# A change to a kernel

A Trainium2 kernel in raw Bass. Each change is traced through the code before it is run; then its result is given, and at the end why.

## The inputs

From the reference program:

~~~python
D_MODEL = 1024
BATCH = 1
SEQ = 512
DEPTH = 2
DEC_BATCH = 8
DEC_SEQ = 1
PAST_LEN = 256
PAGE_SIZE = 128
HEAD_DIM = 64
N_HEADS_A = D_MODEL // HEAD_DIM
N_HEADS_B = D_MODEL // HEAD_DIM
N_KV_B = N_HEADS_B // 4
DILATED = ((128, 1), (512, 4), (2048, 16))
N_DIL = len(DILATED)
BLOCK = 128
ROT_DIM = HEAD_DIM // 4
ROPE_THETA = 500000.0
N_GROUPS = 4
EXPERTS_PER_GROUP = 8
N_EXPERTS = N_GROUPS * EXPERTS_PER_GROUP
TOP_K = 2
D_EXPERT = D_MODEL // 4
N_A_LAYERS = DEPTH // 2
N_B_LAYERS = DEPTH - N_A_LAYERS
SB_BIAS_MIN = 2.0
SB_BIAS_MAX = 8.0
RMS_EPS = 1e-6
NEG_INF = -1e30
kernel_name = "yoco_stickbreak_dilated_hmoe_step"
~~~

The reference program's inputs, by name, type and shape:

~~~text
x_prompt: float32 [1, 512, 1024]
x_sample: float32 [8, 1, 1024]
cache_kv_a: float32 [1, 20, 128, 2, 16, 64]
cache_kv_b1: float32 [8, 128, 2, 4, 64]
cache_kv_b2: float32 [8, 256, 2, 4, 64]
cache_kv_b3: float32 [8, 256, 2, 4, 64]
page_table: int32 [8, 2]
g_attn: float32 [2, 1024]
g_ffn: float32 [2, 1024]
w_qkv_a: float32 [1, 1024, 3072]
w_o_a: float32 [1, 1024, 1024]
sb_bias: float32 [1, 16]
g_kv: float32 [1024]
w_kv_b: float32 [1024, 1536]
k_norm_b: float32 [3, 64]
w_q_b: float32 [1, 1024, 3072]
q_norm_b: float32 [1, 3, 64]
w_o_b: float32 [1, 1024, 1024]
w_router_group: float32 [2, 1024, 4]
b_router_group: float32 [2, 4]
w_router_expert: float32 [2, 1024, 32]
b_router_expert: float32 [2, 32]
w_gate: float32 [2, 32, 1024, 256]
w_up: float32 [2, 32, 1024, 256]
w_down: float32 [2, 32, 256, 1024]
~~~

## The kernel

This version passes the check below. Parts that the changes do not touch are left out, as marked.

~~~python
from contextlib import ExitStack, contextmanager
import numpy as np
import concourse.bass as bass
from concourse import mybir
F32 = mybir.dt.float32
I32 = mybir.dt.int32
ALU = mybir.AluOpType
ACT = mybir.ActivationFunctionType
AX_X = mybir.AxisListType.X
ds = bass.ds
D = 1024
SEQ, DEC = 512, 8
TOK = SEQ + DEC
HALF = TOK // 2
TILES = [(t, 128) for t in range(SEQ // 128)] + [(SEQ // 128, DEC)]
NT = len(TILES)
KT = D // 128
HD = 64
NH = D // HD
NPAIR = NH // 2
PAST, PAGE = 256, 128
# ... lines 22 to 26 left out
NDIL = 3
KQ = 5 * HD
NG, NE, EPG = 4, 32, 8
FE = D // 4
CAP = 64
NOVER = 2 * TOK // CAP
# ... lines 33 to 90 left out
        self.sem, self.total, self.n, self.base = sem, 0, 0, 0
    def on(self, eng):
        self.eng = eng
# ... lines 94 to 106 left out
def flat(ap):
    return ap.rearrange("p a b -> p (a b)")
def build(nc, a, outs):
# ... lines 110 to 112 left out
    y_rows = nc.dram_tensor("y_rows", [2 * TOK, D], F32, kind="Internal").ap()
# ... lines 114 to 118 left out
    with ExitStack() as ctx:
        def sb(name, shape, dt=F32, to=ctx):
            return to.enter_context(nc.sbuf_tensor(name, shape, dt))
        live, ended = [[]], []
        def sem(name):
            live[-1].append(nc.alloc_semaphore(name=name))
            return live[-1][-1]
# ... lines 126 to 135 left out
        def bank(b, n=1):
            return ps[:, 512 * b:512 * (b + n)]
        cst = sb("cst", [128, NCONST])
        x = sb("x", [128, NT, D])
        oT = sb("oT", [128, NPAIR, TOK])
        def C(name):
            return cst[:, CONST[name][0]:CONST[name][1]]
        ident, ones = C("ident"), C("ones")
        s_act, s_dve, s_pool = sem("act_steps"), sem("dve_steps"), sem("pool_steps")
        act_do, dve_do, pool_do = Steps(s_act), Steps(s_dve), Steps(s_pool)
        s_const, s_cleared = sem("const_in"), sem("y_rows_cleared")
        s_x = [sem(f"x_in{t}") for t in range(NT)]
        gain_rows = sb("gain_rows", [128, 2, D])
# ... lines 149 to 155 stand in the diff
            s_r.append(sem(f"router_in{layer}"))
            s_wr.append(sem(f"router_scaled{layer}"))
        def load_router(eng, layer):
            eng.dma_start(wr[:, :, 0:NG], a["w_router_group"][layer].rearrange("(p t) n -> p t n", t=KT)).then_inc(s_r[layer], 16)
            eng.dma_start(wr[:, :, NG:], a["w_router_expert"][layer].rearrange("(p t) n -> p t n", t=KT)).then_inc(s_r[layer], 16)
# ... lines 161 to 167 left out
        def keep_busy(n, b):
            for _ in range(n):
                nc.tensor.matmul(bank(b), ident, cst[:, 0:512], start=True, stop=True)
# ... lines 171 to 225 left out
        PIECE = 2 * D
        slots = sb("slots", [128, 12 * PIECE])
        RING = 16
        HOME = (7, 8, 9, 10, 11, 0, 1, 2, 3, 4, 5, 6)
        def home(i):
            return slots[:, PIECE * i:PIECE * i + PIECE]
# ... lines 232 to 238 left out
        def weights_of_layer(layer):
            s_gin.append([nc.alloc_semaphore(name=f"gate_up_in{s}_{layer}") for s in range(6)])
            s_din.append([nc.alloc_semaphore(name=f"down_in{s}_{layer}") for s in range(6)])
# ... lines 242 to 249 left out
        ARENA = 2 * NT * D
        UW = HD + KQ
        WB = ARENA + KT * TOK
# ... lines 253 to 258 left out
        def load_unit(sp, j, g):
            kv = [ds(g * 512 + which * 256 + j * HD, HD) for which in range(2)]
            sp.dma_start(wB[:, g, :, 0:HD], w_kv[:, :, kv[1]]).then_inc(s_unit[g], 16)
            sp.dma_start(wB[:, g, :, HD:2 * HD], w_kv[:, :, kv[0]]).then_inc(s_unit[g], 16)
            sp.dma_start(wB[:, g, :, 2 * HD:], w_q[:, :, ds(g * D + j * 256, 256)]).then_inc(s_unit[g], 16)
# ... lines 264 to 269 stand in the diff
        EARLY_B = (ARENA + KT * TOK) // PIECE
        EARLY_A = DEC * NCH * D // PIECE
# ... lines 272 to 329 left out
                def _(pool):
                    pool_do.on(pool)
                    pool_do(nc.gpsimd.memset(small[:, 0:1], EPS))
                    pool_do(nc.gpsimd.memset(small[:, 1:2], -0.5))
                    for t in range(NT):
                        norm.power(pool, t)
                    pool_do.done()
                @block.vector
                def _(dve):
                    nc.vector.memset(idle[:, :], 0.0).then_inc(s_idle, 1)
                    dve.wait_ge(norm.s_g, 16)
                    for t, rows in TILES:
                        dve.wait_ge(norm.s_rstd, t + 1)
                        if t >= 2:
                            dve.wait_ge(s_tp, t - 1)
                        nc.vector.scalar_tensor_tensor(
                            out=xn[0:rows, t % 2, :], in0=x[0:rows, t, :], scalar=rs[0:rows, t:t + 1],
                            in1=norm.gb[0][0:rows, :], op0=ALU.mult, op1=ALU.mult).then_inc(s_xn, 1)
# ... lines 348 to 371 left out
        LAST = NPAIR - 1
# ... lines 373 to 780 left out
        def moe(layer, norm):
            L = str(layer)
            def lsem(n):
                return sem(f"{n}_{L}")
# ... lines 785 to 787 left out
            with ExitStack() as ph, nc.Block() as block:
                oT_flat = flat(oT)
                xnT = [oT_flat[:, D * w:D * w + D].rearrange("p (k m) -> p k m", k=KT) for w in range(2)]
                xsT = [oT_flat[:, D * (2 + w):D * (3 + w)].rearrange("p (k c) -> p k c", k=KT) for w in range(2)]
                xs = [sb(f"xs{w}_" + L, [2 * CAP, D], to=ph) for w in range(2)]
                ysb = [sb(f"ysb{w}_" + L, [2 * CAP, D], to=ph) for w in range(2)]
# ... lines 794 to 800 stand in the diff
                    return w.rearrange("p (f d) -> p f d", f=2)
                lg = sb("lg" + L, [128, NT, NG + NE], to=ph)
# ... lines 803 to 805 left out
                oh = sb("oh" + L, [128, 3, NT, NE], to=ph)
# ... lines 807 to 810 left out
                place = sb("place" + L, [128, 2 * NT], to=ph)
                at = sb("at" + L, [128, 2 * NT, CAP], to=ph)
                who = sb("who" + L, [128, 2 * NT, 2, 2, NE // 2], to=ph)
# ... lines 814 to 816 left out
                far = sb("far" + L, [128, NE], to=ph)
# ... lines 818 to 820 left out
                owho = sb("owho" + L, [128, 2 * NT, 2, NOVER], to=ph)
                otab = sb("otab" + L, [CAP, 2, NOVER], to=ph)
                turn_mark = sb("turn_mark" + L, [1, 4], to=ph)
                oidx = sb("oidx" + L, [CAP, 2], I32, to=ph)
# ... lines 825 to 830 stand in the diff
                                      "over_counted", "over_base", "over_known"))
                s_lb = lsem("logits_ready")
                s_xz, s_mark = lsem("xs_cleared"), lsem("mark_cleared")
                s_st = {t: lsem(f"xn_stored_from{t}") for t in (0, NT - 2)}
                s_xs = [lsem(f"xs_in{w}") for w in range(2)]
                s_xt = lsem("xs_half_turned")
                s_xe = [lsem(f"xsT_half_ready{w}") for w in range(2)]
                s_gu = [lsem(f"gate_up_done{q}") for q in range(2)]
                s_si = [lsem(f"silu_ready{q}") for q in range(2)]
                s_h = [lsem(f"h_ready{q}") for q in range(2)]
                s_ht = [lsem(f"h_turned{q}") for q in range(2)]
                s_he = [lsem(f"hT_ready{q}") for q in range(2)]
# ... lines 843 to 852 stand in the diff
# ... lines 853 to 865 left out
                def gate_up(pe, gate, up, q, x, sig):
                    for k in range(KT):
                        for lo, wt in ((CAP, gate), (0, up)):
                            last = nc.tensor.matmul(bank(q)[lo:lo + CAP, 0:FE], x[:, k, :], wt[:, k, :],
                                                    start=(k == 0), stop=(k == KT - 1))
                    last.then_inc(sig, 1)
                def turn_h(pe, q, sig, product=False):
                    for f in range(2):
                        out, cols = bank(6 + q)[:, CAP * f:CAP * f + CAP], h[:, q, f:FE:2]
                        if product or f == 0:
                            last = nc.tensor.matmul(out, cols, ident[0:CAP, 0:CAP], start=True, stop=True)
                        else:
                            last = nc.tensor.transpose(out, cols, ident[0:CAP, 0:CAP])
                    last.then_inc(sig, 1)
                def down(pe, wt, q, sig):
# ... lines 881 to 884 left out
                    last.then_inc(sig, 1)
                def silu(q):
                    return nc.scalar.activation(sg[:, q, :], bank(q)[CAP:2 * CAP, 0:FE], ACT.Silu)
                def mul_up(q):
# ... lines 889 to 906 stand in the diff
                        if prologue:
                            prologue()
                        with eng.Fori(0, count) as m:
                            yield m, count
                        if eng is nc.vector:
# ... lines 912 to 917 stand in the diff
                    load_first(sp, layer, range(early, early + 2))
                    for t, rows in TILES:
# ... lines 920 to 930 left out
                    def used(n):
                        e, k = piece(n)
                        if k == 2:
                            sp.wait_ge(s_dn[e % 2], e // 2 + 1)
                        else:
                            sp.wait_ge(s_gu[e % 2], e // 2 + 1)
                    for n in range(RING, PIECES):
                        used(n - RING)
                        load_piece(sp, layer, n, ring[n % RING])
# ... lines 940 to 955 stand in the diff
                        if t >= 2:
                            pe.wait_ge(s_ev, t - 1)
                        dst = bank(2 * (t % 2), 2).rearrange("p (k m) -> p k m", k=KT)
# ... lines 959 to 988 left out
                    def tables(out, picks, values, width):
                        for n, (k, t) in enumerate([(k, t) for k in range(2) for t in range(NT)]):
                            rows, c = TILES[t][1], NT * k + t
                            for q, v in enumerate(values):
                                last = nc.tensor.matmul(out[CAP * q:CAP * q + CAP, 0:width], picks[0:rows, c, :], v(rows, c),
                                                        start=(n == 0), stop=(n == 2 * NT - 1), skip_group_check=True)
                        return last
# ... lines 996 to 1005 left out
                    def experts(v):
                        n, b = v // 2, v % 2
                        pe.wait_ge(s_xe[b], 2 * n + 2)
                        for q in range(2):
                            e = 2 * v + q
# ... lines 1011 to 1020 stand in the diff
                        for q in range(2):
                            e = 2 * v + q
                            pe.wait_ge(s_ye[q], 2 * v + 1)
                            pe.wait_ge(s_he[q], v + 1)
                            pe.wait_ge(s_down_in[e % 6], 16 * (e // 6) + 16)
                            down(pe, down_of(ring[(6 * v + 4 + q) % RING]), q, s_dn[q])
                    for v in range(NE // 2):
                        experts(v)
# ... lines 1029 to 1048 stand in the diff
                def _(act):
                    for t, rows in TILES:
# ... lines 1051 to 1053 left out
                        src = bank(2 * (t % 2), 2).rearrange("p (k m) -> p k m", k=KT)
# ... lines 1055 to 1064 left out
                    def experts(v, n, b, last_pair=False, stored=None):
                        for q in range(2):
                            act.wait_ge(s_gu[q], v + 1)
                            silu(q).then_inc(s_si[q], 1)
                        if not last_pair:
# ... lines 1070 to 1096 stand in the diff
                    V = nc.vector
# ... lines 1098 to 1174 left out
                    dve_do(V.tensor_tensor(ovm[:, :, :], ovb[0:1, 1:NE + 1].unsqueeze(1).to_broadcast([1, NOVER, NE]),
                                           C("iota")[0:1, 0:NOVER].unsqueeze(2).to_broadcast([1, NOVER, NE]), ALU.is_le))
                    dve_do(V.reduce_sum(ovf[:, 0:NOVER], ovm[:, :, :], AX_X))
# ... lines 1178 to 1183 stand in the diff
                        blk = oblk[:, :, :]
# ... lines 1185 to 1199 left out
                        for n, name in enumerate(("gid", "sid")):
                            over_do(V.tensor_tensor(owho[:, :, n, :], blk, C(name).unsqueeze(2).to_broadcast(wide), ALU.mult))
# ... lines 1202 to 1209 stand in the diff
                            dve.wait_ge(s_si[q], v + 1)
                            mul_up(q).then_inc(s_h[q], 1)
                        for q in range(2):
                            dve.wait_ge(s_ht[q], v + 1)
                            copy_hT(q).then_inc(s_he[q], 1)
                        if stored is not None:
# ... lines 1216 to 1239 stand in the diff
                    def rows_of(table, n, i):
                        return bass.IndirectOffsetOnAxis(ap=table[:, n, i:i + 1], axis=0)
                    def gather(v):
                        if v >= 2:
                            pool.wait_ge(s_xt, 2 * (v - 1))
                        pool.indirect_dma_start(out=xs[v % 2][:, :], out_offset=None, in_=xn_rows, in_offset=rows_of(idx, 0, v),
                                                bounds_check=TOK - 1, oob_is_err=False).then_inc(s_xs[v % 2], 16)
                    def scatter(v):
                        for q in range(2):
                            pool.wait_ge(s_ye[q], 2 * v + 3)
                        pool.indirect_dma_start(out=y_rows, out_offset=rows_of(idx, 1, v), in_=ysb[v % 2][:, :], in_offset=None,
                                                bounds_check=2 * TOK - 1, oob_is_err=False).then_inc(s_yo[v % 2], 16)
# ... lines 1252 to 1264 left out
                    for v in range(PAIRS):
                        if v + 2 < PAIRS:
# ... lines 1267 to 1273 stand in the diff
                        pool.wait_ge(o_row, m + 1)
# ... lines 1275 to 1281 stand in the diff
                        pool.indirect_dma_start(out=y_rows, out_offset=bass.IndirectOffsetOnAxis(ap=oidx[:, 1:2], axis=0),
                                                in_=ysb[0][0:CAP, :], in_offset=None,
                                                bounds_check=2 * TOK - 1, oob_is_err=False).then_inc(o_yo, 16)
                        pool.wait_ge(s_mark, 2 * m + 3)
                        pool.wait_ge(o_yo, 16 * m + 16)
                        mark(2).then_inc(o_free, 1)
            last_norm[0] = norm
# ... lines 1289 to 1322 stand in the diff
            NSTEP, NPART, NCHUNK = sum(STEPS), 8, NT
            UQ = UW // 4
            arena, xT = slots[:, 0:ARENA], slots[:, ARENA:WB].rearrange("p (k m) -> p k m", k=KT)
# ... lines 1326 to 1331 left out
            ranges = ((1, 0, n1), (2, n1, n1 + n2), (0, n1 + n2, S1ROWS))
# ... lines 1333 to 1339 stand in the diff
                pT = arena[:, 8192:10240].rearrange("p (i n) -> p i n", i=2)
# ... lines 1341 to 1358 left out
                rp = late[:, ends[1]:ends[2]].rearrange("p (i t h e) -> p i t h e", i=4, t=NT, h=5)
# ... lines 1360 to 1366 stand in the diff
                                            "rstd_out", "rstd_by_residue", "weights_scaled", "proj_done", "proj_copied", "rope_done",
# ... lines 1368 to 1371 left out
                s_tb, s_tbc, s_qk, s_sev, s_m0, s_mr, s_mo, s_mi, s_nr, s_nn, s_ex, s_tp, s_pta, s_ptd, s_pv, s_oc = (
# ... lines 1373 to 1382 stand in the diff
                    if s < 2:
# ... lines 1384 to 1386 left out
                def _(sp):
# ... lines 1388 to 1417 left out
                    def load_past(c, dst):
                        def rows(cache, step):
                            src = a[cache] if step == 1 else a[cache][:, 0:PAST:step]
                            return src.rearrange("b s c h e -> s b c (h e)")[:, :, c, :]
# ... lines 1422 to 1428 stand in the diff
                    sp.dma_start(rs_rows.rearrange("(t p) -> p t", p=128), rs[:, 0:4], allow_slow_non_contiguous=True).then_inc(s_rso, 16)
# ... lines 1430 to 1456 left out
                        sp.wait_ge(s_kvo[g], 80 * NKV)
# ... lines 1458 to 1467 stand in the diff
# ... lines 1468 to 1562 left out
                    def spread_inverse(j, pair):
# ... lines 1564 to 1566 left out
                        for b in range(4):
                            for h in range(2):
# ... lines 1569 to 1582 stand in the diff
                    for c in range(NCHUNK):
                        project(0, 1, c)
                    for j in range(NKV):
# ... lines 1586 to 1650 left out
                        if j == NKV - 1:
# ... lines 1652 to 1661 stand in the diff
                        n = 3 * j + g
                        act.wait_ge(s_rope, n + 1)
                        nc.scalar.activation(tok[:, g, 0:4, 0:HD], tok[:, g, 0:4, HD:2 * HD], ACT.Copy).then_inc(s_kk, 1)
# ... lines 1665 to 1694 left out
                def _(dve):
                    dve_do.on(dve)
# ... lines 1697 to 1708 stand in the diff
                            w = wB[:, g, :, lo:hi]
                            V.tensor_tensor(w, w, gcol[:, i].unsqueeze(2).to_broadcast([128, KT, hi - lo]), ALU.mult).then_inc(s_ws, 1)
# ... lines 1711 to 1796 left out
                    def keep_pair(j, pair):
                        dve.wait_ge(s_pv, NPART * j + 4 * pair + 4)
                        V.tensor_copy(oT[:, 2 * j + pair, 0:SEQ], bank(2)).then_inc(s_oc, 1)
                    def finish_pair(j, pair):
                        dve.wait_ge(s_oc, 2 * j + pair + 1)
# ... lines 1802 to 1810 stand in the diff
                    V.tensor_scalar(gain[:, :, HD:].rearrange("p g (h e) -> p g h e", h=4),
                                    gn[:, 1].unsqueeze(2).to_broadcast([128, NDIL, 4, HD]), HD ** 0.5, None, ALU.mult).then_inc(s_gain, 1)
# ... lines 1813 to 1931 left out
            SLOTS, QROWS = 128 + S1ROWS, NDIL * DEC
# ... lines 1933 to 1954 left out
                def _(sp):
                    for c, dst in ((0, past_k), (1, past_v)):
                        for g, lo, hi in ranges:
                            sp.dma_start(dst[hi - 1:hi, :, 1, :], kv_out[g][1][:, :, c].rearrange("b a h e -> a b (h e)")).then_inc(s_own[c], 16)
                        if c == 0:
                            sp.dma_start(q_tok[:, :], q_rows.rearrange("g b j n -> (g b) (j n)")).then_inc(s_qin, 16)
                    next_norm.load(sp)
                    load_first(sp, 1, range(ARENA // PIECE))
                    sp.wait_ge(s_kt, DEC)
                    load_first(sp, 1, range(ARENA // PIECE, EARLY_B))
# ... lines 1965 to 2112 left out
                def _(pool):
                    pool_do.on(pool)
                    clear_ended()
                    nc.gpsimd.memset(qm[:, :, :, :], 0.0).then_inc(s_qz, 1)
                    for t in range(NT - 1):
                        next_norm.power(pool, t)
                    pool_do.done()
        s_out = sem("y_stored")
        norm_b, norm_ffn1 = Norm([]), Norm([a["g_ffn"][1]])
# ... lines 2122 to 2127 stand in the diff
            moe(1, norm_ffn1)
# ... lines 2129 to 2150 left out
~~~

## The check

Each version is built for the chip and then run in the instruction-level simulator with its race detector on. The run must end, and the outputs must be finite and agree with the reference within bounds. A version can fail by a data race, a semaphore race, a deadlock, NaN or inf, wrong values, a read of memory that it has not written, or a refusal by the build. The simulator fills memory that was never written with NaN and refuses most reads of bytes that still belong to an earlier tile.

## Change 1, to the kernel above

~~~diff
--- before.py
+++ after.py
@@ -149,7 +149,7 @@
         gain_row2, gain_row = gain_rows[:, 0, :], gain_rows[:, 1, :]
         ss, rs = sb("ss", [128, NT]), sb("rs", [128, NT])
         small = sb("small", [128, 2])
-        wts = sb("wts", [128, 2, NT])
+        wts, wts_far = sb("wts", [128, 2, NT]), sb("wts_far", [128, 2, NT])
         wr, rb, r_gain = sb("wr", [128, KT, NG + NE]), sb("rb", [128, NG + NE]), sb("router_gain", [128, KT])
         s_r, s_wr = [], []
         def router_of_layer(layer):
@@ -264,6 +264,21 @@
         def unit_pieces(g):
             lo, hi = WB + g * KT * UW, WB + (g + 1) * KT * UW
             return [3 * NE - RING + HOME.index(i) for i in range(lo // PIECE, -(-hi // PIECE))]
+        yr = slots[:, 0:ARENA].rearrange("p (k n) -> p k n", n=D)
+        y_last, sel_T = flat(oT)[:, 2 * D:3 * D], flat(oT)[:, 3 * D:3 * D + TOK]
+        s_back = []
+        def rows_of_layer(layer):
+            s_back.append([nc.alloc_semaphore(name=f"y_back{t}_{layer}") for t in range(NT)])
+        def rows_back(eng, layer, k):
+            for t, rows in TILES:
+                r0 = TOK * k + 128 * t
+                eng.dma_start(yr[0:rows, 2 * t + k, :], y_rows[r0:r0 + rows, :]).then_inc(s_back[layer][t], 16)
+        def last_pair(t, rows, b, sig):
+            for n in range(2):
+                last = nc.tensor.matmul(bank(b + n)[0:rows, :], sel_T[:, 128 * t:128 * t + rows], y_last[:, 512 * n:512 * n + 512],
+                                        start=True, stop=True)
+            last.then_inc(sig, 1)
+        rows_of_layer(0)
         phA = ExitStack()
         live.append([])
         xnT = sb("xnT_a", [128, KT, TOK], to=phA)
@@ -794,7 +809,10 @@
                 spare = sb("spare" + L, [128, 4, D], to=ph)
                 xn = [spare[:, w, :] for w in range(NT - 2)] + ysb
                 ring = [home(i) for i in HOME] + [flat(spare[:, 0:2]), flat(spare[:, 2:4]), flat(gain_rows), oT_flat[:, 0:2 * D]]
-                over_w = [home(k) for k in range(3)]
+                over_w = [home(5), home(6), ring[12]]
+                over_xT = ring[13][:, 0:D].rearrange("p (k c) -> p k c", k=KT)
+                over_row = ring[13][:, D:2 * D]
+                LAST = NE // 2 - 1
                 def gate_up_of(w):
                     return w.rearrange("p (k f) -> p k f", k=KT)
                 def down_of(w):
@@ -825,6 +843,9 @@
                 sg = sb("sg" + L, [CAP, 2, FE], to=ph)
                 h = sb("h" + L, [CAP, 2, FE], to=ph)
                 hT = sb("hT" + L, [128, 2, 2, CAP], to=ph)
+                sel = sb("sel" + L, [128, NT, 2, CAP], to=ph)
+                kept = sb("kept" + L, [128, 2, 2, NT], to=ph)
+                share = sb("share" + L, [128, 2, NT, 2], to=ph)
                 s_xn, s_tp, s_ev, s_l, s_ex, s_gx, s_oh, s_rk, s_at, s_tab, s_idx, s_nv, s_ob, s_over = (
                     lsem(n) for n in ("xn_ready", "xn_turned", "xnT_ready", "logits_done", "exp_in",
                                       "exp_ready", "onehot_ready", "ranks_done", "places_ready", "tables_done", "rows_known",
@@ -843,10 +864,10 @@
                 s_dn = [lsem(f"down_done{q}") for q in range(2)]
                 s_ye = [lsem(f"y_half_copied{q}") for q in range(2)]
                 s_yo = [lsem(f"y_stored{w}") for w in range(2)]
-                o_in, o_xt, o_xe, o_gu, o_si, o_h, o_ht, o_he, o_dn, o_ye, o_yo, o_at, o_tab, o_row, o_xs, o_free = (
-                    lsem("over_" + n) for n in ("in", "turned", "xsT", "gate_up", "silu", "h", "h_turned", "hT", "down",
-                                                "copied", "stored", "places", "tables", "rows", "xs", "y_free"))
-                s_end = lsem("over_all_stored")
+                o_in, o_dn, o_ye, o_yo, o_row, o_free = (
+                    lsem("over_" + n) for n in ("in", "down", "copied", "stored", "rows", "y_free"))
+                s_end, o_back, o_added = lsem("over_all_stored"), lsem("over_rows_back"), lsem("over_rows_added")
+                s_sel, s_selt = lsem("picks_ready"), lsem("picks_turned")
                 ROUNDS = NE // 4
                 PIECES = 3 * NE
                 HALFK = KT // 2
@@ -889,18 +910,18 @@
                     return nc.vector.tensor_tensor(h[:, q, :], sg[:, q, :], bank(q)[0:CAP, 0:FE], ALU.mult)
                 def copy_hT(q):
                     return nc.vector.tensor_copy(hT[:, q].rearrange("p f c -> p (f c)"), bank(6 + q)[:, 0:2 * CAP])
-                def copy_y_left(w, q):
-                    return nc.scalar.activation(ysb[w][CAP * q:CAP * q + CAP, 0:512], bank(4 + q)[0:CAP, :], ACT.Copy)
-                def copy_y_right(w, q):
-                    return nc.vector.tensor_copy(ysb[w][CAP * q:CAP * q + CAP, 512:D], bank(4 + q)[CAP:2 * CAP, :])
+                def copy_y_left(dst, q):
+                    return nc.scalar.activation(dst[CAP * q:CAP * q + CAP, 0:512], bank(4 + q)[0:CAP, :], ACT.Copy)
+                def copy_y_right(dst, q):
+                    return nc.vector.tensor_copy(dst[CAP * q:CAP * q + CAP, 512:D], bank(4 + q)[CAP:2 * CAP, :])
                 def over_count(eng):
                     eng.wait_ge(s_over, 1)
                     return eng.value_load(over_i[0:1, NOVER:NOVER + 1], min_val=0, max_val=NOVER)
                 def all_stored(eng):
                     for w in range(2):
-                        eng.wait_ge(s_yo[w], 16 * ROUNDS)
+                        eng.wait_ge(s_yo[w], 16 * (ROUNDS - w))
                 @contextmanager
-                def further_blocks(eng, prologue=None, count=None):
+                def further_blocks(eng, prologue=None, count=None, epilogue=None):
                     if count is None:
                         count = over_count(eng)
                     with eng.If(count > 0):
@@ -912,6 +933,8 @@
                             eng.wait_ge(o_free, count + 1)
                             nc.vector.memset(sg[:, 0, 0:1], 0.0).then_inc(s_end, 1)
                             eng.wait_ge(s_end, 1)
+                        if epilogue:
+                            epilogue()
                 @block.sync
                 def _(sp):
                     open_ring(sp, s_ye + [o_dn, o_ye, o_free])
@@ -940,16 +963,25 @@
                     if layer == 0:
                         sp.dma_start(gcol[:, 0], a["g_kv"].rearrange("(p t) -> p t", t=KT)).then_inc(s_gcol, 16)
                         sp.dma_start(gcol[:, 1], a["g_attn"][1].rearrange("(p t) -> p t", t=KT)).then_inc(s_gcol, 16)
-                        for g in range(NDIL):
-                            for n in unit_pieces(g):
-                                used(n)
-                            load_unit(sp, 0, g)
-                    with further_blocks(sp, lambda: all_stored(sp)) as (m, _):
+                        for n in unit_pieces(0):
+                            used(n)
+                        load_unit(sp, 0, 0)
+                    for i in range(ARENA // PIECE):
+                        used(PIECES - RING + HOME.index(i))
+                    all_stored(sp)
+                    rows_back(sp, layer, 0)
+                    def add_far_rows():
+                        sp.wait_ge(s_end, 1)
+                        for i, (k, t) in enumerate([(k, t) for k in range(2) for t in range(NT)]):
+                            r0, rows = TOK * k + 128 * t, TILES[t][1]
+                            if i:
+                                sp.wait_ge(o_added, i)
+                            sp.dma_start(over_row[0:rows, :], y_rows[r0:r0 + rows, :]).then_inc(o_back, 16)
+                    with further_blocks(sp, epilogue=add_far_rows) as (m, _):
                         e = sp.value_load(over_i[0:1, ds(m, 1)], min_val=0, max_val=NE - 1)
                         sp.wait_ge(o_dn, m + 1)
                         for k in range(3):
                             sp.dma_start(over_w[k], weight_rows(layer, e, k)).then_inc(o_in, 16)
-                    all_stored(sp)
                 @block.tensor
                 def _(pe):
                     def turn_x(t, rows):
@@ -1011,10 +1043,16 @@
                             pe.wait_ge(s_gate_up_in[e % 6], 32 * (e // 6) + 32)
                             gate_up(pe, gate_up_of(ring[(6 * v + 2 * q) % RING]), gate_up_of(ring[(6 * v + 2 * q + 1) % RING]), q,
                                     xsT[b][:, :, CAP * q:CAP * q + CAP], s_gu[q])
-                        if v < NE // 2 - 1:
+                        if v < LAST:
                             pe.wait_ge(s_xs[1 - b], 16 * (n + b) + 16)
                             for half in range(2):
                                 turn_half(pe, 1 - b, half, s_xt)
+                        else:
+                            pe.wait_ge(s_sel, 1)
+                            for t, rows in TILES:
+                                last = nc.tensor.transpose(bank(2 + t // 4)[:, 128 * (t % 4):128 * (t % 4) + rows],
+                                                           sel[0:rows, t].rearrange("p q c -> p (q c)"), ident[0:rows, 0:rows])
+                            last.then_inc(s_selt, 1)
                         for q in range(2):
                             pe.wait_ge(s_h[q], v + 1)
                             turn_h(pe, q, s_ht[q])
@@ -1029,20 +1067,20 @@
                     if layer == 0:
                         keep_busy(5, 2)
                     def over_tables():
-                        pe.wait_ge(o_at, 1)
-                        tables(bank(7), at, [lambda rows, c: owho[0:rows, c].rearrange("p s i -> p (s i)")], 2 * NOVER).then_inc(o_tab, 1)
+                        pe.wait_ge(s_at, 3)
+                        tables(bank(7), at, [lambda rows, c: owho[0:rows, c].rearrange("p s i -> p (s i)")], 2 * NOVER).then_inc(s_tab, 1)
                     with further_blocks(pe, over_tables) as (m, _):
                         pe.wait_ge(o_in, 48 * m + 48)
-                        pe.wait_ge(o_xs, 16 * m + 16)
+                        pe.wait_ge(s_xs[0], 16 * m + 16 * ROUNDS + 16)
                         for k in range(KT):
                             last = nc.tensor.matmul(bank(2)[:, CAP * k:CAP * k + CAP], xs[0][0:CAP, k:D:KT], ident[0:CAP, 0:CAP],
                                                     start=True, stop=True)
-                        last.then_inc(o_xt, 1)
-                        pe.wait_ge(o_xe, m + 1)
-                        gate_up(pe, gate_up_of(over_w[0]), gate_up_of(over_w[1]), 0, xsT[0][:, :, 0:CAP], o_gu)
-                        pe.wait_ge(o_h, m + 1)
-                        turn_h(pe, 0, o_ht, product=True)
-                        pe.wait_ge(o_he, m + 1)
+                        last.then_inc(s_xt, 1)
+                        pe.wait_ge(s_xe[0], m + NE // 2 + 1)
+                        gate_up(pe, gate_up_of(over_w[0]), gate_up_of(over_w[1]), 0, over_xT[:, :, 0:CAP], s_gu[0])
+                        pe.wait_ge(s_h[0], m + NE // 2 + 1)
+                        turn_h(pe, 0, s_ht[0], product=True)
+                        pe.wait_ge(s_he[0], m + NE // 2 + 1)
                         pe.wait_ge(o_ye, 2 * m + 1)
                         down(pe, down_of(over_w[2]), 0, o_dn)
                 @block.scalar
@@ -1070,27 +1108,33 @@
                             for half in range(2):
                                 act.wait_ge(s_xt, 2 * v + half + 3)
                                 copy_half(1 - b, half).then_inc(s_xe[1 - b], 1)
+                        else:
+                            act.wait_ge(s_selt, 1)
+                            nc.scalar.activation(sel_T[:, 0:SEQ], bank(2), ACT.Copy)
+                            nc.scalar.activation(sel_T[:, SEQ:TOK], bank(3)[:, 0:DEC], ACT.Copy)
                         if stored is not None:
                             act.wait_ge(s_yo[b], stored)
                         for q in range(2):
                             act.wait_ge(s_dn[q], v + 1)
-                            copy_y_left(b, q).then_inc(s_ye[q], 1)
+                            copy_y_left(y_last if last_pair else ysb[b], q).then_inc(s_ye[q], 1)
                     experts(0, 0, 0)
                     experts(1, 0, 1)
                     experts(2, 1, 0, stored=16)
                     with act.Fori(1, ROUNDS - 1) as i:
                         experts(2 * i + 1, i, 1, stored=16 * i)
                         experts(2 * i + 2, i + 1, 0, stored=16 * i + 16)
-                    experts(NE // 2 - 1, ROUNDS - 1, 1, last_pair=True, stored=16 * (ROUNDS - 1))
+                    experts(NE // 2 - 1, ROUNDS - 1, 1, last_pair=True)
+                    all_stored(act)
+                    rows_back(act, layer, 1)
                     with further_blocks(act) as (m, _):
-                        act.wait_ge(o_xt, m + 1)
-                        nc.scalar.activation(xsT[0][:, :, 0:CAP], bank(2).rearrange("p (k c) -> p k c", k=KT),
-                                             ACT.Copy).then_inc(o_xe, 1)
-                        act.wait_ge(o_gu, m + 1)
-                        silu(0).then_inc(o_si, 1)
+                        act.wait_ge(s_xt, m + NE + 1)
+                        nc.scalar.activation(over_xT[:, :, 0:CAP], bank(2).rearrange("p (k c) -> p k c", k=KT),
+                                             ACT.Copy).then_inc(s_xe[0], 1)
+                        act.wait_ge(s_gu[0], m + NE // 2 + 1)
+                        silu(0).then_inc(s_si[0], 1)
                         act.wait_ge(o_dn, m + 2)
                         act.wait_ge(o_free, m + 1)
-                        copy_y_left(0, 0).then_inc(o_ye, 1)
+                        copy_y_left(ysb[0], 0).then_inc(o_ye, 1)
                 @block.vector
                 def _(dve):
                     dve_do.on(dve)
@@ -1178,6 +1222,22 @@
                     dve_do(V.tensor_scalar(ovf[:, 0:NOVER], ovf[:, 0:NOVER], float(NE - 1), None, ALU.min))
                     dve_do(V.tensor_copy(ovf[:, NOVER:NOVER + 1], ovb[0:1, NE:NE + 1]))
                     V.tensor_copy(over_i[:, :], ovf[:, :]).then_inc(s_over, 1)
+                    fits, others = (flat(kept[:, n]) for n in range(2))
+                    dve_do(V.tensor_scalar(fits, place[:, :], float(CAP), None, ALU.is_lt))
+                    dve_do(V.tensor_tensor(kept[:, 1], oh[:, 0:2, :, NE - 2], oh[:, 0:2, :, NE - 1], ALU.add))
+                    dve_do(V.tensor_scalar(others, others, -1.0, 1.0, ALU.mult, ALU.add))
+                    dve_do(V.tensor_tensor(others, others, fits, ALU.mult))
+                    dve_do(V.tensor_scalar(fits, fits, -1.0, 1.0, ALU.mult, ALU.add))
+                    V.tensor_tensor(wts_far[:, :, :], wts[:, :, :], kept[:, 0], ALU.mult)
+                    dve_do(V.tensor_tensor(share[:, :, :, :], oh[:, 0:2, :, NE - 2:NE], wts[:, :, :].unsqueeze(3).to_broadcast([128, 2, NT, 2]), ALU.mult))
+                    dve_do(V.tensor_tensor(wts[:, :, :], wts[:, :, :], kept[:, 1], ALU.mult))
+                    picks = [sel[:, :, :, :], who[:, :, :, :, :].rearrange("p c q n i -> p (c q n i)").rearrange("p (t q c) -> p t q c", t=NT, q=2)]
+                    for k in range(2):
+                        ins = V.tensor_tensor(picks[k], at[:, NT * k:NT * k + NT, :].unsqueeze(2).to_broadcast([128, NT, 2, CAP]),
+                                              share[:, k].unsqueeze(3).to_broadcast([128, NT, 2, CAP]), ALU.mult)
+                    dve_do(ins)
+                    V.tensor_tensor(picks[0], picks[0], picks[1], ALU.add).then_inc(s_sel, 1)
+                    dve.wait_ge(s_sel, 1)
                     over_do = Steps(lsem("over_steps"))
                     over_do.on(dve)
                     def over_places():
@@ -1202,8 +1262,8 @@
                         over_do(V.tensor_scalar(flat(st[:, 0:2, :]), flat(st[:, 0:2, :]), -float(CAP), float(CAP), ALU.mult, ALU.add))
                         over_do(V.tensor_tensor(place[:, :], place[:, :], flat(st[:, 0:2, :]), ALU.add))
                         V.tensor_tensor(at[:, :, :], C("iota64").unsqueeze(1).to_broadcast([128, 2 * NT, CAP]),
-                                        place[:, :].unsqueeze(2).to_broadcast([128, 2 * NT, CAP]), ALU.is_equal).then_inc(o_at, 1)
-                        dve.wait_ge(o_tab, 1)
+                                        place[:, :].unsqueeze(2).to_broadcast([128, 2 * NT, CAP]), ALU.is_equal).then_inc(s_at, 1)
+                        dve.wait_ge(s_tab, 2)
                         over_do(V.tensor_scalar(flat(otab), bank(7)[0:CAP, 0:2 * NOVER], float(NOROW), None, ALU.add))
                     def experts(v, b, stored=None):
                         for q in range(2):
@@ -1216,24 +1276,31 @@
                             dve.wait_ge(s_yo[b], stored)
                         for q in range(2):
                             dve.wait_ge(s_dn[q], v + 1)
-                            copy_y_right(b, q).then_inc(s_ye[q], 1)
+                            copy_y_right(y_last if v is LAST else ysb[b], q).then_inc(s_ye[q], 1)
                     experts(0, 0)
                     experts(1, 1)
                     experts(2, 0, stored=16)
                     with dve.Fori(1, ROUNDS - 1) as i:
                         experts(2 * i + 1, 1, stored=16 * i)
                         experts(2 * i + 2, 0, stored=16 * i + 16)
-                    experts(NE // 2 - 1, 1, stored=16 * (ROUNDS - 1))
+                    experts(LAST, 1)
                     dve_do.done()
-                    with further_blocks(dve, over_places) as (m, _):
+                    def add_far_rows():
+                        for i, (k, t) in enumerate([(k, t) for k in range(2) for t in range(NT)]):
+                            rows = TILES[t][1]
+                            dve.wait_ge(o_back, 16 * i + 16)
+                            V.scalar_tensor_tensor(out=x[0:rows, t, :], in0=over_row[0:rows, :], scalar=wts_far[0:rows, k, t:t + 1],
+                                                   in1=x[0:rows, t, :], op0=ALU.mult, op1=ALU.add).then_inc(o_added, 1)
+                        dve.wait_ge(o_added, 2 * NT)
+                    with further_blocks(dve, over_places, epilogue=add_far_rows) as (m, _):
                         dve.wait_ge(o_free, m + 1)
                         V.tensor_copy(oidx[:, :].unsqueeze(2), otab[:, :, ds(m, 1)]).then_inc(o_row, 1)
-                        dve.wait_ge(o_si, m + 1)
-                        mul_up(0).then_inc(o_h, 1)
-                        dve.wait_ge(o_ht, m + 1)
-                        copy_hT(0).then_inc(o_he, 1)
+                        dve.wait_ge(s_si[0], m + NE // 2 + 1)
+                        mul_up(0).then_inc(s_h[0], 1)
+                        dve.wait_ge(s_ht[0], m + NE // 2 + 1)
+                        copy_hT(0).then_inc(s_he[0], 1)
                         dve.wait_ge(o_dn, m + 2)
-                        copy_y_right(0, 0).then_inc(o_ye, 1)
+                        copy_y_right(ysb[0], 0).then_inc(o_ye, 1)
                 @block.gpsimd
                 def _(pool):
                     PAIRS = NE // 2
@@ -1267,7 +1334,8 @@
                             gather(v + 2)
                         elif v == PAIRS - 2:
                             count = over_count(pool)
-                        scatter(v)
+                        if v < LAST:
+                            scatter(v)
                     with further_blocks(pool, lambda: all_stored(pool), count) as (m, _):
                         def mark(n):
                             return nc.gpsimd.tensor_tensor(turn_mark[:, n:n + 1], turn_mark[:, 3:4], turn_mark[:, 3:4], ALU.mult)
@@ -1275,7 +1343,7 @@
                         mark(0).then_inc(s_mark, 1)
                         pool.indirect_dma_start(out=xs[0][0:CAP, :], out_offset=None, in_=xn_rows,
                                                 in_offset=bass.IndirectOffsetOnAxis(ap=oidx[:, 0:1], axis=0),
-                                                bounds_check=TOK - 1, oob_is_err=False).then_inc(o_xs, 16)
+                                                bounds_check=TOK - 1, oob_is_err=False).then_inc(s_xs[0], 16)
                         pool.wait_ge(s_mark, 2 * m + 2)
                         pool.wait_ge(o_ye, 2 * m + 3)
                         mark(1).then_inc(s_mark, 1)
@@ -1289,34 +1357,41 @@
             if layer == 0:
                 return
             with ExitStack() as ph, nc.Block() as block:
-                yr = sb("yr" + L, [128, 2 * NT, D], to=ph)
-                s_gt, s_cb = [lsem(f"y_back{k}") for k in range(2 * NT)], lsem("y_added")
-                def rows_back(eng, k):
-                    for t, rows in TILES:
-                        r0 = TOK * k + 128 * t
-                        eng.dma_start(yr[0:rows, 2 * t + k, :], y_rows[r0:r0 + rows, :]).then_inc(s_gt[2 * t + k], 16)
+                s_lp, s_add, s_cb = lsem("last_pair_done"), lsem("y_weighed"), lsem("y_added")
+                s_near = lsem("y_first_added")
+                BANK = (0, 2, 4, 6, 0)
                 @block.sync
                 def _(sp):
-                    rows_back(sp, 0)
                     for t, rows in TILES:
-                        sp.wait_ge(s_cb, 2 * t + 2)
+                        sp.wait_ge(s_cb, t + 1)
                         dst = y_prompt[0, 128 * t:128 * t + 128, :] if t < 4 else y_sample[:, 0, :]
                         sp.dma_start(dst, x[0:rows, t, :]).then_inc(s_out, 16)
                     sp.wait_ge(s_out, 16 * NT)
-                @block.scalar
-                def _(act):
-                    rows_back(act, 1)
+                @block.tensor
+                def _(pe):
+                    for t, rows in TILES:
+                        if t == NT - 1:
+                            pe.wait_ge(s_near, 1)
+                        last_pair(t, rows, BANK[t], s_lp)
+                @block.gpsimd
+                def _(pool):
+                    for t, rows in TILES:
+                        pool.wait_ge(s_back[layer][t], 32)
+                        far = yr[0:rows, 2 * t + 1, :]
+                        nc.gpsimd.scalar_tensor_tensor(out=far, in0=far, scalar=wts[0:rows, 1, t:t + 1], in1=x[0:rows, t, :],
+                                                       op0=ALU.mult, op1=ALU.add).then_inc(s_add, 1)
                 @block.vector
                 def _(dve):
-                    n = 0
+                    V = nc.vector
                     for t, rows in TILES:
-                        for k in range(2):
-                            dve.wait_ge(s_gt[2 * t + k], 16)
-                            nc.vector.scalar_tensor_tensor(out=x[0:rows, t, :], in0=yr[0:rows, 2 * t + k, :],
-                                                           scalar=wts[0:rows, k, t:t + 1], in1=x[0:rows, t, :],
-                                                           op0=ALU.mult, op1=ALU.add).then_inc(s_cb, 1)
-                            n += 1
-                            dve.wait_ge(s_cb, n)
+                        near, far, xt = yr[0:rows, 2 * t, :], yr[0:rows, 2 * t + 1, :], x[0:rows, t, :]
+                        dve.wait_ge(s_back[layer][t], 32)
+                        dve.wait_ge(s_lp, t + 1)
+                        V.scalar_tensor_tensor(out=near, in0=near, scalar=wts[0:rows, 0, t:t + 1], in1=bank(BANK[t], 2)[0:rows, :],
+                                               op0=ALU.mult, op1=ALU.add).then_inc(s_near, 1)
+                        dve.wait_ge(s_near, t + 1)
+                        dve.wait_ge(s_add, t + 1)
+                        V.tensor_tensor(xt, near, far, ALU.add).then_inc(s_cb, 1)
         @scoped
         def layer_b(norm, next_norm):
             STEPS, STEP0 = (4, 2, 2), (0, 4, 6)
@@ -1333,7 +1408,6 @@
             s_past = [sem(f"bs_past_{n}_in") for n in "kv"]
             live.append([])
             with ExitStack() as ph, nc.Block() as block:
-                yr = arena[:, :].rearrange("p (k n) -> p k n", n=D)
                 sc = [arena[:, 0:4096].rearrange("p (h b k) -> p h b k", h=4, b=4),
                       arena[:, 4096:6144].rearrange("p (h b k) -> p h b k", h=4, b=4),
                       arena[:, 6144:8192].rearrange("p (h b k) -> p h b k", h=4, b=4)]
@@ -1360,7 +1434,8 @@
                 gn = late[:, ends[2]:ends[3]].rearrange("p (i g e) -> p i g e", i=2, g=NDIL)
                 gain = late[:, ends[3]:ends[4]].rearrange("p (g n) -> p g n", g=NDIL)
                 junk = flat(sq)[:, 0:D]
-                s_gt = [sem(f"b_y_back{t}") for t in range(NT)]
+                PROD_BANK, TURN_BANK = (0, 2, 6, 4, 2), (4, 2, 6, 4, 2)
+                s_lp = sem("b_last_pair_done")
                 s_kvo = [sem(f"b_kv_stored{g}") for g in range(NDIL)]
                 s_cb, s_xt, s_xc, s_gn, s_gain, s_rso, s_rsi, s_ws, s_proj, s_ev, s_rope, s_kk = (
                     sem("b_" + n) for n in ("y_added", "x_turned", "xT_ready", "head_gains_in", "gain_ready",
@@ -1373,10 +1448,6 @@
                     sem("b_" + n) for n in ("qk_turned", "qk_copied", "scores_done", "scores_read", "near_max", "far_max", "max_out",
                                             "max_in", "far_max_ready", "near_max_ready", "exp_ready", "p_turned", "p_copied_act",
                                             "p_copied_dve", "pv_done", "o_read"))
-                def rows_back(eng, k, some=TILES):
-                    for t, rows in some:
-                        r0 = TOK * k + 128 * t
-                        eng.dma_start(yr[0:rows, 2 * t + k, :], y_rows[r0:r0 + rows, :]).then_inc(s_gt[t], 16)
                 def turned_bank(g, f):
                     return bank(3 if (g, f) == (2, 2) else 6 + f % 2)
                 def p_blocks(s):
@@ -1422,7 +1493,8 @@
                         sp.dma_start(dst[:, :, 0, :], rows("cache_kv_b1", 1)).then_inc(s_past[c], 16)
                         sp.dma_start(dst[0:n1 - 1, :, 1, :], rows("cache_kv_b2", 4)).then_inc(s_past[c], 16)
                         sp.dma_start(dst[n1:n1 + n2 - 1, :, 1, :], rows("cache_kv_b3", 16)).then_inc(s_past[c], 16)
-                    rows_back(sp, 0)
+                    load_unit(sp, 0, 1)
+                    load_unit(sp, 0, 2)
                     sp.dma_start(gn[:, 0], a["k_norm_b"].partition_broadcast(128)).then_inc(s_gn, 16)
                     sp.dma_start(gn[:, 1], a["q_norm_b"][0].partition_broadcast(128)).then_inc(s_gn, 16)
                     sp.wait_ge(norm.s_rstd, NT)
@@ -1458,10 +1530,8 @@
                 @block.tensor
                 def _(pe):
                     def turn_x(t, rows):
-                        pe.wait_ge(s_cb, 2 * t + 2)
-                        if t >= 3:
-                            pe.wait_ge(s_xc, t - 2)
-                        dst = bank(2 + 2 * (t % 3), 2).rearrange("p (k m) -> p k m", k=KT)
+                        pe.wait_ge(s_cb, 3 * t + 3)
+                        dst = bank(TURN_BANK[t], 2).rearrange("p (k m) -> p k m", k=KT)
                         for kt in range(KT):
                             last = nc.tensor.transpose(dst[:, kt, 0:rows], x[0:rows, t, kt:D:KT], ident[0:rows, 0:rows])
                         last.then_inc(s_xt, 1)
@@ -1569,14 +1639,20 @@
                                 last = nc.tensor.matmul(bank(3)[64 * h:64 * h + 64, 128 * b:128 * b + 128],
                                                         inverse[:, pair, b, h:h + 1].to_broadcast([128, HD]), ident, start=True, stop=True)
                         last.then_inc(s_ib, 1)
-                    keep_busy(6, 0)
+                    last_pair(*TILES[0], PROD_BANK[0], s_lp)
+                    last_pair(*TILES[1], PROD_BANK[1], s_lp)
+                    keep_busy(2, 6)
                     turn_x(*TILES[0])
-                    keep_busy(1, 0)
+                    last_pair(*TILES[2], PROD_BANK[2], s_lp)
                     project(0, 0, 0)
                     turn_x(*TILES[1])
+                    pe.wait_ge(s_xc, 1)
+                    last_pair(*TILES[3], PROD_BANK[3], s_lp)
                     turn_x(*TILES[2])
                     project(0, 0, 1)
                     turn_x(*TILES[3])
+                    pe.wait_ge(s_xc, 2)
+                    last_pair(*TILES[4], PROD_BANK[4], s_lp)
                     turn_x(*TILES[4])
                     for c in range(2, NCHUNK):
                         project(0, 0, c)
@@ -1652,10 +1728,9 @@
                             spread_inverse(j, 1)
                 @block.scalar
                 def _(act):
-                    rows_back(act, 1)
                     for t, rows in TILES:
                         act.wait_ge(s_xt, t + 1)
-                        src = bank(2 + 2 * (t % 3), 2).rearrange("p (k m) -> p k m", k=KT)
+                        src = bank(TURN_BANK[t], 2).rearrange("p (k m) -> p k m", k=KT)
                         nc.scalar.activation(xT[:, :, 128 * t:128 * t + rows], src[:, :, 0:rows], ACT.Copy).then_inc(s_xc, 1)
                         norm.square(act, t, junk)
                     def turned(j, g):
@@ -1697,12 +1772,15 @@
                     V = nc.vector
                     dve_do(V.memset(tok[:, :, 4, :], 0.0))
                     def add_back(t, rows):
+                        xt = x[0:rows, t, :]
+                        dve.wait_ge(s_back[0][t], 32)
                         for k in range(2):
-                            dve.wait_ge(s_gt[t], 32)
-                            V.scalar_tensor_tensor(out=x[0:rows, t, :], in0=yr[0:rows, 2 * t + k, :],
-                                                   scalar=wts[0:rows, k, t:t + 1], in1=x[0:rows, t, :],
+                            V.scalar_tensor_tensor(out=xt, in0=yr[0:rows, 2 * t + k, :], scalar=wts[0:rows, k, t:t + 1], in1=xt,
                                                    op0=ALU.mult, op1=ALU.add).then_inc(s_cb, 1)
-                            dve.wait_ge(s_cb, 2 * t + k + 1)
+                            dve.wait_ge(s_cb, 3 * t + k + 1)
+                        dve.wait_ge(s_lp, t + 1)
+                        V.tensor_tensor(xt, xt, bank(PROD_BANK[t], 2)[0:rows, :], ALU.add).then_inc(s_cb, 1)
+                        dve.wait_ge(s_cb, 3 * t + 3)
                     def scale(j, g):
                         dve.wait_ge(s_unit[g], 48 * j + 48)
                         for i, (lo, hi) in enumerate(((0, 2 * HD), (2 * HD, UW))):
@@ -1802,9 +1880,10 @@
                         dve.wait_ge(s_ib, 2 * j + pair + 1)
                         o = oT[:, 2 * j + pair, 0:SEQ]
                         V.tensor_tensor(o, o, bank(3), ALU.mult).then_inc(s_ibc, 1)
+                    add_back(*TILES[0])
                     dve.wait_ge(s_gcol, 32)
                     scale(0, 0)
-                    for t, rows in TILES:
+                    for t, rows in TILES[1:]:
                         add_back(t, rows)
                     dve.wait_ge(s_gn, 32)
                     dve_do(V.tensor_scalar(gain[:, :, 0:HD], gn[:, 0], HD ** 0.5, None, ALU.mult))
@@ -2122,6 +2201,7 @@
         with ExitStack() as phM:
             moe(0, norm)
         router_of_layer(1)
+        rows_of_layer(1)
         with ExitStack() as phB:
             layer_b(norm_b, norm_ffn1)
         with ExitStack() as phM:
~~~

### Trace

1. Hunks in order:
- `wts_far` is added beside `wts`.
- `yr` (slots, 0:ARENA), `y_last` (oT 2D:3D), `sel_T` (oT 3D:3D+TOK), `s_back`, `rows_back` and `last_pair` become shared helpers.
- `over_w` moves to home(5), home(6), ring[12]. `over_xT` and `over_row` lie in ring[13].
- `sel`, `kept`, `share` are added, with `s_sel`, `s_selt`, `o_back`, `o_added`. Overflow steps reuse the main semaphores.
- `all_stored` waits for 16*(ROUNDS - w), and `further_blocks` gains an epilogue.
- Sync: waits for arena pieces, then `rows_back` k=0, then the overflow loop.
- Tensor: the last pair turns `sel` into banks 2 and 3.
- Scalar: copies banks 2 and 3 to `sel_T`, puts left halves in `y_last`, then runs `rows_back` k=1.
- Vector: computes the new weights and picks, writes `y_last`, adds far rows. Pool skips the last scatter.
- Layer 1 ending and `layer_b`: last-pair products in PSUM are added to x. `rows_of_layer(1)` is called.

2. Are the shared regions inside their tensors? `oT` has 8*520 = 4160 floats per partition. `sel_T` ends at 3072+520 = 3592. ARENA = 2*5*1024 = 10240 = five pieces, homes 0..4. Both fit.

3. May `y_last` and `sel_T` overwrite xsT? xsT[0] is 2D:3D and was last read by pair 14. xsT[1] is 3D:4D and is read by pair 15's `gate_up`. ACT writes `sel_T` after `act.wait_ge(s_selt, 1)`, and that increment follows both gate_ups on the tensor queue, where matmuls complete in program order. `y_last` is written after `s_dn[q]` reaches 16. Those writes are ordered.

4. Do the arena read-backs overwrite live weights? For i = 0..4, `HOME.index(i)` is 5..9, so n = 85..89, pieces of pair 14. `used` waits for `s_gu` or `s_dn` to reach 15. ACT issues its half after `s_dn` reached 16. The k=0 and k=1 destinations are different planes of `yr`. No overlap remains.

5. Store counts: Pool now scatters pairs 0..14, eight on w=0 (128) and seven on w=1 (112). `16 * (ROUNDS - w)` gives 128 and 112. The counts match. ACT's last pair no longer writes ysb, so dropping `stored` is consistent.

6. Picks: `who` has 2*NT*2*2*16 = 640 floats per partition, and `picks[1]` needs 5*2*64 = 640. The tables that read `who` were signalled by `s_tab`; the DVE wait for its first value stands in omitted lines. `sel` is [token, t, q, c], so its turn gives (q c) on partitions, matching rows CAP*q of `y_last`. The weights for experts 30 and 31 are removed from `wts` by `kept[:, 1]`, so nothing is counted twice. Whether rows 8..127 of tile 4 in `wts` were written is in omitted lines.

7. PSUM at pair 15, entry: is bank 2 free when `sel` is turned into it? Its previous content is xs of pair 15, turned during pair 14. PE waits `s_xe[b]` for 2*7+2 = 16 at the start of `experts(15)`, so ACT has read both halves. The entry is ordered.

8. PSUM at pair 15, exit: what keeps bank 2 until ACT has read it? ACT runs silu(0), silu(1), `act.wait_ge(s_selt, 1)`, then `nc.scalar.activation(sel_T[:, 0:SEQ], bank(2), ACT.Copy)` and the bank(3) copy. Neither copy increments anything. The next ACT signal is `copy_y_left(...).then_inc(s_ye[q], 1)`.
PE after `s_selt` proceeds as follows:
- wait `s_h[q]` ≥ 16, from DVE `mul_up`, which needs `s_si` = 16, incremented by silu before the copies;
- turn_h into banks 6 and 7;
- wait `s_ye[q]` ≥ 2*15+1 = 31. With one opening increment and two per pair, pairs 0..14 give 1+30 = 31, so pair 15's copies are not included;
- wait `s_he[q]` ≥ 16, from DVE `copy_hT`, which depends on `s_ht` from PE only;
- wait `s_down_in`, a weight DMA;
- down into banks 4 and 5.
Then the loop `for v in range(NE // 2): experts(v)` ends and the next lines are `if layer == 0:` / `keep_busy(5, 2)`.

9. `keep_busy(n, b)` is printed whole: `nc.tensor.matmul(bank(b), ident, cst[:, 0:512], start=True, stop=True)`, with no wait. It writes all 512 columns of bank 2 on all partitions. ACT's read of that bank has no path to PE: every wait in step 8 is met without the copy having finished. Could the old code have had this gap? No: before the change bank 2 was last read by `copy_half` for pair 15, closed by `s_xe`. The new reader is behind that wait, so `keep_busy` now conflicts with it. The Trainium skill's PSUM page says two engines on the same bank and quadrant at once collide, and that order must come from a semaphore. A late copy would also put constants into `sel_T`. This code runs in layer 0 whatever the routing.

10. Overflow weights: `over_w[0]` is home(5), ring index 10, piece 90, read by pair 15's `gate_up`. Sync waits for pieces 85..89, for stores through pair 14, and for `o_dn` ≥ 1. The later ACT test `o_dn` ≥ m+2 shows that first value is the opening increment. Nothing covers pair 15, so a load could overwrite piece 90. It needs count > 0.

11. Overflow rows: ACT's `rows_back` reads `y_rows` while Pool's overflow scatter may write it, with only `all_stored` before both. Zeroed weights protect the value but not the order. This also needs count > 0.

12. `layer_b` banks: PROD (0,2,6,4,2), TURN (4,2,6,4,2). Tile 3's product in bank 4 waits `s_xc` 1, the reader of tile 0's turn in bank 4. Tile 4's product in bank 2 waits `s_xc` 2. Turns wait `s_cb` 3t+3, after DVE read the product. `keep_busy(2, 6)` precedes tile 2's product on the same engine. These are ordered.

13. Layer 1 ending: BANK (0,2,4,6,0). Tile 4 waits `s_near` 1, after tile 0's read of bank 0. Pool's operands are all SBUF. `s_cb` now counts t+1, matching the sync waits.

14. Weighing: the first fault met is the unordered pair on PSUM bank 2 in layer 0, `keep_busy(5, 2)` against ACT's `sel_T` copy. It is in straight code and independent of data. Steps 10 and 11 add races only if an expert overflows. The forecast is that the race detector reports a data race, with wrong values as a less likely first report.

Verdict before the run: it fails with a data race (chance of passing: 7 in 100).

### Result

The version was refused by the build.

~~~text
ValueError: I-11165: Engine Pool is invalid for TensorScalarPtr instruction. Must be DVE. A scalar_tensor_tensor runs only on the Vector engine (DVE), and the compiler refuses the program. Use nc.vector.scalar_tensor_tensor
  line 2208, in build: moe(1, norm_ffn1)
  line 129, in run: stage(*args, **kw)
  line 1376, in moe: @block.gpsimd
  line 1381, in _: nc.gpsimd.scalar_tensor_tensor(out=far, in0=far, scalar=wts[0:rows, 1, t:t + 1], in1=x[0:rows, t, :],
~~~

## Trying a fix

The build refuses `nc.gpsimd.scalar_tensor_tensor` in the ending of `moe(1, norm_ffn1)`: the message admits that instruction on DVE only, and the change moved the second row's weighing to Pool. No other Pool call of that name is printed. Two Pool `tensor_tensor` calls, multiply by a broadcast weight, then add `x`, keep the work on Pool. The add reads the product, so it needs a wait, and `s_add` becomes two counts a tile. The refusal hides steps 9, 10 and 11 of the trace, all from order lost around pair 15. They need a count after the `sel_T` copies that the tensor queue awaits, `used` for pieces 90 to 92, and `s_back` before the overflow scatters. The first also guards bank 2 in the overflow loop.

~~~diff
--- before.py
+++ after.py
@@ -978,4 +978,6 @@
                                 sp.wait_ge(o_added, i)
                             sp.dma_start(over_row[0:rows, :], y_rows[r0:r0 + rows, :]).then_inc(o_back, 16)
+                    for n in range(PIECES - 6, PIECES - 3):
+                        used(n)
                     with further_blocks(sp, epilogue=add_far_rows) as (m, _):
                         e = sp.value_load(over_i[0:1, ds(m, 1)], min_val=0, max_val=NE - 1)
@@ -1065,4 +1067,5 @@
                     for v in range(NE // 2):
                         experts(v)
+                    pe.wait_ge(s_xe[1], NE // 2 + 2)
                     if layer == 0:
                         keep_busy(5, 2)
@@ -1111,6 +1114,6 @@
                         else:
                             act.wait_ge(s_selt, 1)
-                            nc.scalar.activation(sel_T[:, 0:SEQ], bank(2), ACT.Copy)
-                            nc.scalar.activation(sel_T[:, SEQ:TOK], bank(3)[:, 0:DEC], ACT.Copy)
+                            nc.scalar.activation(sel_T[:, 0:SEQ], bank(2), ACT.Copy).then_inc(s_xe[1], 1)
+                            nc.scalar.activation(sel_T[:, SEQ:TOK], bank(3)[:, 0:DEC], ACT.Copy).then_inc(s_xe[1], 1)
                         if stored is not None:
                             act.wait_ge(s_yo[b], stored)
@@ -1337,5 +1340,9 @@
                         if v < LAST:
                             scatter(v)
-                    with further_blocks(pool, lambda: all_stored(pool), count) as (m, _):
+                    def rows_read():
+                        all_stored(pool)
+                        for t in range(NT):
+                            pool.wait_ge(s_back[layer][t], 32)
+                    with further_blocks(pool, rows_read, count) as (m, _):
                         def mark(n):
                             return nc.gpsimd.tensor_tensor(turn_mark[:, n:n + 1], turn_mark[:, 3:4], turn_mark[:, 3:4], ALU.mult)
@@ -1379,6 +1386,7 @@
                         pool.wait_ge(s_back[layer][t], 32)
                         far = yr[0:rows, 2 * t + 1, :]
-                        nc.gpsimd.scalar_tensor_tensor(out=far, in0=far, scalar=wts[0:rows, 1, t:t + 1], in1=x[0:rows, t, :],
-                                                       op0=ALU.mult, op1=ALU.add).then_inc(s_add, 1)
+                        nc.gpsimd.tensor_tensor(far, far, wts[0:rows, 1, t:t + 1].to_broadcast([rows, D]), ALU.mult).then_inc(s_add, 1)
+                        pool.wait_ge(s_add, 2 * t + 1)
+                        nc.gpsimd.tensor_tensor(far, far, x[0:rows, t, :], ALU.add).then_inc(s_add, 1)
                 @block.vector
                 def _(dve):
@@ -1391,5 +1399,5 @@
                                                op0=ALU.mult, op1=ALU.add).then_inc(s_near, 1)
                         dve.wait_ge(s_near, t + 1)
-                        dve.wait_ge(s_add, t + 1)
+                        dve.wait_ge(s_add, 2 * t + 2)
                         V.tensor_tensor(xt, near, far, ALU.add).then_inc(s_cb, 1)
         @scoped
~~~

Pool already runs `tensor_tensor` in this kernel, so the refusal should go. `s_add` reaches 2 * t + 2 per tile. `s_xe[1]` ends its pairs at 16 and the two copies make it 18, which the tensor queue awaits. Neither read-back depends on Pool's overflow steps, so those waits cannot close a cycle. The broadcast weight on Pool and left-out lines, such as unwritten rows of `wts` or banks used by `project`, remain the risks. Chance of passing: 62 in 100.

The patched version passed the check.

The run confirms the Pool form: the build accepts two `tensor_tensor` calls with a broadcast weight, so the patch cures the refusal; it was not run on a chip. No run tested the hunks for steps 9 to 11 alone. "all from order lost around pair 15" is false of step 11, whose read-backs were placed before the overflow loop. The fused operation becomes two with a wait; `nc.vector` was another place.

## Why change 1 failed

Engine and operation alone decide the case: a `scalar_tensor_tensor` runs on the Vector engine only, whatever its operands, semaphores or routing. The rule comes from the build's message. Before the change both weighted additions of this ending were issued as `nc.vector.scalar_tensor_tensor`, which protected these lines.

On a chip. The build refuses this version, so no program exists and nothing reaches a chip.

The trace in hindsight. Step 13 stopped short. It closed the Pool block with the true sentence "Pool's operands are all SBUF", which tests the memory and assumes that Pool can issue the operation. Step 1 also left out that a `scalar_tensor_tensor` had moved to `@block.gpsimd`. Step 14 is false in its forecast: the first fault met was the build's refusal, not the unordered pair on bank 2.

Steps 8 and 9 recount correctly: 1 + 30 = 31 on `s_ye`, and no wait orders `keep_busy(5, 2)` after the read of bank 2. That race is likely real, but no version was run with it in place and the build past the refusal. The patched version closes it with the wait for `s_xe[1]` at 18.

The orderings missing in step 10 and, for ACT's `rows_back`, in step 11 recount correctly too (home(5) is piece 80 + 10 = 90). The patched version adds both; whether its run had any overflow blocks is not shown, so neither gap is confirmed by a run.

To carry over. When a change moves an operation to another engine's block, check first that this engine may issue that very operation, here `scalar_tensor_tensor` on Pool, and only then its operands' memory and its waits. A refusal by the build comes before any race.
